# A change to a kernel

A Trainium2 kernel in raw Bass. Each change is traced through the code before it is run; then its result is given, and at the end why.

## The inputs

From the reference program:

~~~python
D_MODEL = 1024
BATCH = 1
SEQ = 256
DEPTH = 2
N_MIXERS = 2
N_META = 16
D_FF = 2816
CONV_WIDTH = 3
HEAD_DIM = 64
V_DIM = 2 * HEAD_DIM
N_HEADS = D_MODEL // (2 * HEAD_DIM)
ROT_DIM = HEAD_DIM // 4
ROPE_THETA = 500000.0
Q_BLOCK = 128
FRONT_PAD = Q_BLOCK - N_META
N_CONV_LAYERS = (DEPTH + N_MIXERS - 1) // N_MIXERS
N_ATTN_LAYERS = DEPTH // N_MIXERS
NORM_EPS = 1e-6
SUBLN_EPS = 1e-5
NEG_INF = -1e30
DEPTH_2 = 1
HEAD_DIM_2 = 128
DSA_HEADS = 4
MOBA_HEADS = 4
IDX_HEADS = 8
IDX_DIM = 64
DSA_TOPK_MAX = 256
MOBA_BLOCK = 256
MOBA_TOPK = 3
D_FF_2 = -(-8 * D_MODEL // 768) * 256
ROPE_THETA_2 = 10000.0
EPS = 1e-6
NEG = -1e30
DSA_Q_BLOCK = 128
MOBA_Q_BLOCK = 32
DSA_W = DSA_HEADS * HEAD_DIM_2
MOBA_W = MOBA_HEADS * HEAD_DIM_2
IN_SIZES = (DSA_W, DSA_W, DSA_W, IDX_HEADS * IDX_DIM, IDX_DIM, IDX_HEADS,
            MOBA_W, MOBA_W, MOBA_W, D_MODEL, D_MODEL)
IN_W = sum(IN_SIZES)
N_MOD = 6
_drawn_inputs = setup_inputs
def setup_inputs(seed=0):
    out = dict(first_inputs(seed))
    for name, value in second_inputs(seed + 1).items():
        if name != "x":
            out[name + "_2"] = value
    return out
def setup_inputs(seed=0):
    import zlib
    import numpy as np
    out = dict(_drawn_inputs(seed))
    spreads = {}
    factors = {'attn_subln_g': 4.648,
     'ln_ffn2': 3.121,
     'b_mod_2': 3.16,
     'g_mix_norm_2': 8.0,
     'g_ffn_norm_2': 6.875,
     'g_q_dsa_2': 8.0,
     'g_k_dsa_2': 8.0,
     'g_q_moba_2': 8.0,
     'g_k_moba_2': 8.0}
    for name, (base, spread) in spreads.items():
        noise = np.random.default_rng([zlib.crc32(name.encode()), seed]).standard_normal(out[name].shape)
        drawn = base * np.exp(spread * noise) if base else spread * noise
        out[name] = __import__('jax').numpy.asarray(drawn.astype(out[name].dtype))
    for name, factor in factors.items():
        out[name] = (out[name] * factor).astype(out[name].dtype)
    return out
~~~

## The kernel

This version passes the check below. Parts that the changes do not touch are left out, as marked.

~~~python
import math
from contextlib import ExitStack
import numpy as np
import concourse.bass as bass
from concourse import mybir
F32, F32R, BF16 = mybir.dt.float32, mybir.dt.float32r, mybir.dt.bfloat16
ACT = mybir.ActivationFunctionType
ALU = mybir.AluOpType
AX = mybir.AxisListType
P = 128
D = 1024
KT = D // P
SEQ, META = 256, 16
TOK = SEQ + META
FF = 2816
FT = FF // P
UNIT = 2048
RING = 4
# ... lines 19 to 41 left out
class Stage:
    def __init__(self, plan, name, units, tiles, tokens, k_outer, quad_banks=False, tail=False):
        self.name, self.units, self.tiles, self.T = name, units, tiles, tokens
# ... lines 45 to 57 left out
        for n in range(units):
            if k_outer:
# ... lines 60 to 64 left out
            if last:
                done += 8 if k_outer else GROUP
# ... lines 67 to 74 left out
def build(nc, w_units, mod_units, x_in, vectors, constants, tables2, out):
    ctx = ExitStack()
    with ctx:
# ... lines 78 to 82 left out
        stages = {}
        def stage(name, key, units, tiles, tokens, k_outer, quad=False):
            stages[key] = Stage(plan, name, units, tiles, tokens, k_outer, quad,
                                tail=k_outer and key not in ("br_dsa", "br_moba"))
        for layer in range(2):
            stage("gate_up", ("up", 2 * layer), 22, 44, TOK, False)
            stage("down", ("down", 2 * layer), 11, 8, TOK, True)
            if layer == 0:
# ... lines 91 to 93 left out
                stage("down", ("down", 1), 11, 8, TOK, True)
            else:
# ... lines 96 to 98 left out
                stage("down", ("down", 3), 11, 8, SEQ, True)
# ... lines 100 to 104 left out
        stage("down", ("down", 4), 11, 8, SEQ, True)
        n_units = plan["u"]
        assert n_units % RING == 0
        S0, I0, E0, A0, X0 = {}, {}, {}, {}, {}
        silus = given = events = a_tiles = x_tiles = 0
        for key, n_silu, n_event, n_tiles, x in (
                (("up", 0), 11, 11, FT, 8), ("conv_in", 0, 4, 8, 8), (("up", 1), 11, 11, FT, 8),
                (("up", 2), 11, 11, FT, 8), ("qkv", 0, 4, 8, 8), (("up", 3), 11, 11, FT, 8),
                ("w_in", 0, 2, 8, 8), ("br", 0, 4, 8, 0), (("up", 4), 11, 11, FT, 8)):
            S0[key], I0[key], E0[key], A0[key], X0[key] = silus, given, events, a_tiles, x_tiles
# ... lines 115 to 117 left out
        a_bytes = FT * TOK * 4
        mod_bytes = 8 * 256 * 4
        acc_bytes = MOD_PER * 256 * 4
        arena_at = -(-nc.sbuf_base // 32) * 32
        sb("arena", [P, (2 * a_bytes + mod_bytes + acc_bytes + 64) // 4])
        def at(name, offset, shape, dt=F32):
# ... lines 124 to 132 stand in the diff
        v1 = at("v1", free2, [P, 3, HEADS1, P])
        o1 = at("o1", 2 * a_bytes, [P, HEADS1, SEQ])
        KB = 1024
        qkv2 = {n: at(n, i * 4 * KB, [P, 4, SEQ]) for i, n in enumerate(("q_a", "k_a"))}
        v_a = at("v_a", 8 * KB, [P, 2, HEADS2, P])
        qkv2["q_b"] = at("q_b", 16 * KB, [P, 4, SEQ])
        qkv2["k_b"] = at("k_b", 20 * KB, [P, 4, SEQ])
        v_b = at("v_b", 24 * KB, [P, 2, HEADS2, P])
        v2_T = at("v2_T", 12 * KB, [P, 4, SEQ])
        qi = at("qi", 28 * KB, [P, 4, SEQ])
        gates = at("gates", 32 * KB, [P, 16, SEQ])
        work1 = at("work1", 48 * KB, [P, 4, SEQ])
        work2 = at("work2", 52 * KB, [P, 4, SEQ])
        tab = at("tab", 56 * KB, [P, 4, SEQ])
        o2_hi = at("o2_hi", 0, [P, 8, SEQ], F32R)
        o2_lo = at("o2_lo", 8 * KB, [P, 8, SEQ], F32R)
        z_hi = at("z_hi", 16 * KB, [P, 8, SEQ], F32R)
        z_lo = at("z_lo", 24 * KB, [P, 8, SEQ], F32R)
        raw = sb("raw_weights", [P, RING, UNIT])
# ... lines 152 to 159 stand in the diff
        norm_at = -(-nc.sbuf_base // 32) * 32
        sb("norm_area", [P, 5 * TOK])
        def norm_part(name, offset, shape, dt=F32):
            return nc.alloc_sbuf_tensor_at(name, shape, dt, offset=norm_at + offset)
# ... lines 164 to 177 left out
        silu_c = sb("silu_c", [P, KT])
# ... lines 179 to 190 left out
        ps = ctx.enter_context(nc.psum_tensor("ps", [P, 8, 512], F32))
        raw_loaded = [sem(f"raw_loaded{i}") for i in range(RING)]
# ... lines 193 to 195 left out
        S = {n: sem(n) for n in (
            "hi_ready", "lo_ready", "weights_used", "tile_done", "tile_evicted",
            "x_hi_ready", "x_ready", "act_in_ready", "a_hi_ready", "a_ready", "silu_done",
# ... lines 199 to 220 left out
        def _(sp):
            sp.dma_start(vec[:, :], vectors).then_inc(vectors_loaded, 16)
            sp.dma_start(h[:, :, :], x_in).then_inc(h_loaded, 16)
            for s in range(RING):
                sp.dma_start(raw[:, s, :], w_units[s]).then_inc(raw_loaded[s], 16)
            with sp.Fori(1, n_units // RING) as i:
                for s in range(RING):
                    sp.wait_ge(S["lo_ready"], RING * i + (s - RING + 1))
                    sp.dma_start(raw[:, s, :], w_units[RING * i + s]).then_inc(raw_loaded[s], 16)
            sp.wait_ge(out_stored, 16 * KT)
        @block.gpsimd
        def _(gp):
# ... lines 233 to 235 left out
            for u in range(MOD_UNITS):
                if u:
                    gp.wait_ge(S["mod_used"], u)
                if u == 3 * MOD_PER:
                    gp.wait_ge(S["a_ready"], A0["up", 3])
# ... lines 241 to 244 left out
        def _(pe):
            c = Count()
            def three_pass(dst, slot, col, hi, lo, start, stop):
                wh, wl = w_hi[:, slot, col:col + P], w_lo[:, slot, col:col + P]
                pe.matmul(dst, wh, hi, start=start, stop=False)
                pe.matmul(dst, wh, lo, start=False, stop=False)
                return pe.matmul(dst, wl, hi, start=False, stop=stop)
# ... lines 252 to 259 left out
            def group(st, g, xs, i=0, x_base=None, bank_busy=None, between=None):
                for half in range(2):
                    u = st.u0 + 2 * g + half + (1 if st.name == "w_in" else 0)
                    pe.wait_ge(S["lo_ready"], u + 1 + 4 * i)
                    for kk in range(4):
                        k = 4 * half + kk
                        if x_base is not None:
                            pe.wait_ge(S["x_ready"], x_base + k + 1)
                        for m in range(GROUP):
                            t = st.t0 + GROUP * g + m + (4 if st.name == "w_in" else 0)
                            if k == 0:
                                wait_bank(st, t, 8 * i)
                                if bank_busy is not None:
                                    bank_busy(m)
                            ins = three_pass(ps[:, st.bank(t), 0:st.T], u % RING, (kk * GROUP + m) * P,
                                             xs[0][:, k, 0:st.T], xs[1][:, k, 0:st.T], k == 0, k == KT - 1)
                            if k == KT - 1:
                                ins.then_inc(S["tile_done"], 1)
                        if between is not None:
                            for job in between.get(k, ()):
                                job()
                    if half == 0:
                        ins.then_inc(S["weights_used"], 1)
            def slab(st, xs, a_base, n, kk, tiles):
                u, k = st.u0 + n, 2 * n + kk
                pe.wait_ge(S["lo_ready"], u + 1)
                pe.wait_ge(S["a_ready"], a_base + k + 1)
                for m in tiles:
                    three_pass(ps[:, st.bank(st.t0 + m), 0:st.T], u % RING, (kk * 8 + m) * P,
                               xs[0][:, k, 0:st.T], xs[1][:, k, 0:st.T], k == 0, False)
            def k_outer(st, xs, a_base, done=(), done_units=0, busy=None):
                for n in range(st.units):
                    u = st.u0 + n
                    pe.wait_ge(S["lo_ready"], u + 1)
                    last = n == st.units - 1
                    order = [(kk, m) for kk in range(2) for m in range(8)]
                    if last:
                        order = [(kk, m) for m in range(8) for kk in range(2)]
                    if n < done_units:
                        order = [(kk, m) for kk, m in order if m not in done]
                    for kk, m in order:
                        k = 2 * n + kk
                        if m == 0:
                            pe.wait_ge(S["a_ready"], a_base + k + 1)
                        if k == 0:
                            wait_bank(st, st.t0 + m)
                            if busy is not None and m in busy:
                                busy[m]()
                        ins = three_pass(ps[:, st.bank(st.t0 + m), 0:st.T], u % RING, (kk * 8 + m) * P,
                                         xs[0][:, k, 0:st.T], xs[1][:, k, 0:st.T], k == 0, k == 2 * st.units - 1)
                        if k == 2 * st.units - 1:
                            ins.then_inc(S["tile_done"], 1)
                    if not last:
                        ins.then_inc(S["weights_used"], 1)
# ... lines 314 to 336 left out
            def mod_sums(part, bank):
                pe.wait_ge(S["mod_used"], MOD_PER * (part + 1))
# ... lines 339 to 342 left out
            def wait_side(part, m=None):
                if part is not None and m in (None, 2):
                    pe.wait_ge(S["mod_evicted"], part + 1)
                if m in (None, 3):
                    pe.wait_ge(S["rstd_kept"], c.now("rstd_kept"))
# ... lines 348 to 350 left out
            def group_0(st, x_base, part=None):
                between = {KT - 2: [lambda: column_sums(st.T, side_bank(st))]}
                if part is not None:
                    between[3] = [lambda: mod_sums(part, mod_bank(st))]
# ... lines 355 to 378 stand in the diff
            stats(TOK, side_bank(conv))
            first_groups(conv, X0["conv_in"], 0)
            with pe.Fori(0, 2) as i:
                group(conv, 2, (x_hi, x_lo), i)
                group(conv, 3, (x_hi, x_lo), i)
            k_outer(stages["conv_out"], (a_hi, a_lo), A0["conv_in"])
            stats(TOK, side_bank(stages["up", 1]))
            gate_up(1, X0["up", 1])
            k_outer(stages["down", 1], (a_hi, a_lo), A0["up", 1])
            stats(TOK, side_bank(stages["up", 2]))
            gate_up(2, X0["up", 2], 1)
            k_outer(stages["down", 2], (a_hi, a_lo), A0["up", 2])
# ... lines 391 to 428 left out
            def turn_p(s):
# ... lines 430 to 432 left out
                for w, at_key in enumerate((0, META, META + P)[:s % 2 + 2]):
                    ins = pe.transpose(ps[:, 6, w * P:(w + 1) * P], pair_b[:, 0, at_key:at_key + P], ident)
# ... lines 435 to 453 left out
            def head_spread(heads, banks):
                pe.wait_ge(S["head_columns"], c.now("head_sums"))
                for h, bank in zip(heads, (b for b in banks for _ in range(2))):
# ... lines 457 to 471 left out
            xs = (x_hi, x_lo)
# ... lines 473 to 475 left out
            group(qkv, 1, xs, between={
# ... lines 477 to 479 left out
            group(qkv, 2, xs, between={
# ... lines 481 to 486 left out
            group(qkv, 3, xs, between={
# ... lines 488 to 491 left out
            group(qkv, 4, xs, between={
# ... lines 493 to 498 left out
            group(qkv, 5, xs, between={
# ... lines 500 to 509 left out
            rot(3, 1, bank=5)
            values(11)
            rot(3, 3)
            pe.wait_ge(S["rotation_read"], 15)
# ... lines 514 to 520 stand in the diff
            for s in range(12, 16):
                if s < 15:
                    scores(s + 1)
                turn_p(s)
# ... lines 525 to 536 left out
            subln_spread(1, bank=6)
            pe.wait_ge(S["o_evicted"], 16)
            last_reads = {m: (lambda n: lambda: pe.wait_ge(S["act_in_ready"], I0["qkv"] + n))(n)
                          for m in range(8) for bank, n in ((7, 3), (6, 4)) if attn_out.bank(attn_out.t0 + m) == bank}
# ... lines 541 to 547 stand in the diff
            stats(SEQ, 7, evict=False)
            def small_group():
                u = w_in.u0
                pe.wait_ge(S["lo_ready"], u + 1)
                for k in range(KT):
                    pe.wait_ge(S["x_ready"], X0["w_in"] + k + 1)
# ... lines 554 to 561 stand in the diff
                for name, n in (("v_stored", c.now("turned")), ("rotation_read", c.now("rotated")),
                                ("head_std", c.now("head_sums")), ("normed_heads", c.now("head_spread") - 4),
                                ("o_evicted", c.now("pv_done"))):
                    if n:
# ... lines 566 to 582 left out
            def idx_scores(r):
                qt, heads = ((0, range(8)), (1, range(4)), (1, range(4, 8)))[r]
# ... lines 585 to 588 left out
                for b, i in enumerate(heads):
# ... lines 590 to 627 left out
            def turn_p2(s):
# ... lines 629 to 631 left out
                for comp in range(2):
                    for kt in range(n):
                        col = (comp * n + kt) * P
                        ins = pe.transpose(ps[:, 6, col:col + P], pair_b[:, comp, kt * P:(kt + 1) * P], ident)
# ... lines 636 to 646 left out
                                        pT2[:, comp * n + kt, :], start=kt == 0, stop=kt == n - 1)
                ins.then_inc(S["pv_done"], 1)
                c.up("pv_done")
            def qk_jobs(name):
# ... lines 651 to 656 stand in the diff
                3: [lambda: idx_scores(0)], 6: [lambda: idx_scores(1)]})
            group(w_in, 2, xs, between={
                0: [lambda: turn_v(0, 0)], 1: [lambda: turn_v(0, 1)], 2: [lambda: idx_scores(2)]})
            group(w_in, 3, xs, between=qk_jobs("q_a"))
            group(w_in, 4, xs, between=qk_jobs("k_a"))
            group(w_in, 5, xs, between={
# ... lines 663 to 666 left out
            group(w_in, 6, xs, between={
# ... lines 668 to 672 left out
            group(w_in, 7, xs, between=qk_jobs("k_b"))
            group(w_in, 8, xs, between={
# ... lines 675 to 678 left out
            group(w_in, 9, xs, between={1: [lambda: turn_p2(7)], 2: [lambda: values2(7)]})
            group(w_in, 10, xs)
            bank7_free()
            k_outer(stages["br_dsa"], (o2_hi, o2_lo), A0["w_in"])
            k_outer(stages["br_moba"], (o2_hi[:, 4:8, :], o2_lo[:, 4:8, :]), A0["w_in"] + 4)
# ... lines 684 to 690 stand in the diff
            nxt = [0]
            def chain(ins):
                ins.then_inc(S["vec_chain"], 1)
                dve.wait_ge(S["vec_chain"], c.up("vec_chain"))
            def low_part(u, i=0):
                dve.wait_ge(S["hi_ready"], u + 1 + 4 * i)
                dve.tensor_tensor(w_lo[:, u % RING, :], raw[:, u % RING, :], w_hi[:, u % RING, :].bitcast(F32),
                                  ALU.subtract).then_inc(S["lo_ready"], 1)
# ... lines 699 to 706 left out
            def low_half():
# ... lines 708 to 712 left out
                ins = dve.tensor_tensor(w_lo[:, u % RING, cols], raw[:, u % RING, cols],
                                        w_hi[:, u % RING, cols].bitcast(F32), ALU.subtract)
# ... lines 715 to 719 left out
            def gated_eviction(n, g, i=0):
# ... lines 721 to 723 left out
                gate, up = pair_a[:, :, 0:T], pair_b[:, :, 0:T]
                if A0["up", n] + g > 0:
                    dve.wait_ge(S["a_ready"], A0["up", n] + 2 * g + 4 * i)
                dve.wait_ge(S["tile_done"], t + 2 + 8 * i)
                if n < 4:
                    dve.tensor_tensor(gate, ps[:, b:b + 2, 0:T], bcast(rstd, T), ALU.mult).then_inc(S["tile_evicted"], 2)
# ... lines 730 to 732 left out
                if n < 4:
                    dve.tensor_tensor(up, ps[:, b + 2:b + 4, 0:T], bcast(rstd, T), ALU.mult).then_inc(S["tile_evicted"], 2)
                else:
                    dve.tensor_copy(up, ps[:, b + 2:b + 4, 0:T]).then_inc(S["tile_evicted"], 2)
                dve.wait_ge(S["tile_evicted"], st.evicted(t + 4) + 8 * i)
                dve.wait_ge(S["silu_done"], S0["up", n] + g + 1 + 2 * i)
# ... lines 739 to 745 stand in the diff
                    split_to(st.u0 + 2 * g + 5)
                    gated_eviction(n, g)
                split_to(st.u0 + 9)
                with dve.Fori(0, 4) as i:
# ... lines 750 to 758 left out
            def mod_part(part):
                for n in range(MOD_PER):
                    dve.wait_ge(mod_loaded, 16 * (MOD_PER * part + n + 1))
                    if part == 0 and n == 0:
                        dve.wait_ge(S["silu_c_ready"], 1)
                    elif n == 0:
                        dve.wait_ge(S["mod_psum"], part)
                    acc = mod_acc[:, n, :]
                    chain(dve.tensor_scalar(acc, mod_w[:, 0, :], silu_c[:, 0:1], None, ALU.mult))
                    for j in range(1, 8):
                        ins = dve.scalar_tensor_tensor(acc, mod_w[:, j, :], silu_c[:, j:j + 1], acc, ALU.mult, ALU.add)
# ... lines 770 to 773 left out
            def mod_evict(part, bank):
                cols = slice(2 * MOD_PER * part, 2 * MOD_PER * (part + 1))
                dve.wait_ge(S["mod_psum"], part + 1)
                dve.tensor_tensor(mod[:, cols], ps[:, bank, 288:288 + 2 * MOD_PER],
                                  vec[:, V_BMOD + 2 * MOD_PER * part:V_BMOD + 2 * MOD_PER * (part + 1)],
                                  ALU.add).then_inc(S["mod_evicted"], 1)
            def down(n, mod_work=iter(())):
                st = stages["down", n]
# ... lines 782 to 797 left out
            def root(T, between=None):
# ... lines 799 to 801 left out
                if between is not None:
                    between()
                dve.wait_ge(S["rstd_spread"], c.up("rstd_spread"))
            def tail(st, gain, nx, next_gain, shift=None, normed=True, part=None):
                T = st.T
                off = TOK - T
                split_to(nx.u0 + 1)
                if normed:
# ... lines 810 to 813 left out
                    root(T, between=lambda: low_half())
                update_and_prepare(T, off, gain, next_gain, shift, normed, nx, spread=ps[:, side_bank(nx), :], part=part,
                                   src=None if normed else st)
            def second_gains(part):
                mod_evict(part, 6)
# ... lines 819 to 823 left out
                for w in range(2):
                    chain(dve.tensor_tensor(gain2[:, 8 * w:8 * w + 8], gain2[:, 8 * w:8 * w + 8],
                                            vec[:, V_GMIX + 8 * w:V_GMIX + 8 * w + 8], ALU.mult))
            def update_and_prepare(T, off, gain, next_gain, shift, normed, nx, update=True, spread=None, part=None, src=None, between=None):
# ... lines 828 to 833 stand in the diff
                            if m >= 2:
                                dve.wait_ge(S["h_ready"], n_h + m - 1)
                            dve.tensor_tensor(pair_a[:, m % 2, 0:T], f[:, m, 0:T], spread[:, 0:T], ALU.mult)\
                               .then_inc(S["vec_chain"], 1)
                            c.up("vec_chain")
                    k = m - 1
                    if update and 0 <= k < 8:
# ... lines 841 to 846 left out
                        dve.scalar_tensor_tensor(h[:, k, off:off + T], scaled, gain[:, k:k + 1], h[:, k, off:off + T],
                                                 ALU.mult, ALU.add).then_inc(S["h_ready"], 1)
                    k = m - 2
# ... lines 850 to 857 stand in the diff
                        between[m]()
                if update:
                    c.up("h_ready", 8)
# ... lines 861 to 865 left out
                if part is not None:
                    second_gains(part)
                else:
                    low_half()
                root(T, between=low_half)
                for m in range(8 + 2):
                    if m < 8:
                        dve.tensor_tensor(f[:, m, 0:T], h[:, m, off:off + T], spread[:, 0:T], ALU.mult)\
# ... lines 874 to 876 left out
                    if 0 <= k < 8:
                        dve.wait_ge(S["vec_chain"], c.now("vec_chain") - (1 if m < 8 else 0))
                        dve.tensor_scalar(f[:, k, 0:T], f[:, k, 0:T], next_gain[:, k:k + 1], shift[:, k:k + 1],
                                          ALU.mult, ALU.add).then_inc(S["full_ready"], 1)
# ... lines 881 to 887 stand in the diff
                if deferred:
                    root(nx.T, between=lambda: split_to(nx.u0 + 5))
                    dve.tensor_copy(rstd[:, 0:nx.T], ps[:, side_bank(nx), 0:nx.T]).then_inc(S["rstd_kept"], 1)
                    if part is not None:
                        mod_evict(part, 6 if nx.quad else nx.bank(nx.t0 + 6))
# ... lines 893 to 902 left out
            for n in range(4):
                dve.tensor_scalar(g_out[:, 8 * n:8 * n + 8], ln(n // 2, 1 + 4 * (n % 2)), 0.5, None, ALU.mult)
            dve.tensor_scalar(g_out[:, 48:49], vec[:, V_SUB:V_SUB + 1], 1.0 - LAMBDA_INIT, None, ALU.mult)
            dve.tensor_tensor(lam[:, 0:2], vec[:, V_LAM:V_LAM + 4:2], vec[:, V_LAM + 1:V_LAM + 4:2], ALU.mult)
            dve.wait_ge(h_loaded, 16)
            update_and_prepare(TOK, 0, None, ln(0, 0), None, False, stages["up", 0], update=False,
                               between={5: lambda: split_to(1)})
# ... lines 910 to 916 left out
            chain(dve.tensor_tensor(lam[:, 4:5], lam[:, 2:3], lam[:, 3:4], ALU.subtract))
# ... lines 918 to 920 left out
            down(0, mod_part(0))
            conv = stages["conv_in"]
            tail(stages["down", 0], g_out[:, 0:8], conv, ln(0, 2))
            before_evictions(conv, part=0)
            for g in range(6):
# ... lines 926 to 928 left out
                if g < 4:
                    for q, dst in enumerate((pair_a, pair_b)):
                        dve.wait_ge(S["tile_done"], t + 2 + 2 * q)
                        dve.tensor_tensor(dst[:, :, :], ps[:, b + 2 * q:b + 2 * q + 2, 0:TOK], bcast(rstd, TOK),
                                          ALU.mult).then_inc(S["tile_evicted"], 2)
                    dve.wait_ge(S["tile_evicted"], conv.evicted(t + 4))
                    chain(dve.tensor_tensor(pair_a[:, :, :], pair_a[:, :, :], pair_b[:, :, :], ALU.mult))
                    taps = [V_CONV + 8 * j + 2 * g for j in range(3)]
                    for back in range(3):
                        for m in range(2):
                            y, w = f[:, 2 * g + m, back:TOK], vec[:, taps[2 - back] + m:taps[2 - back] + m + 1]
                            if back == 0:
                                ins = dve.tensor_scalar(y, pair_a[:, m, :], w, None, ALU.mult)
                            else:
                                ins = dve.scalar_tensor_tensor(y, pair_a[:, m, 0:TOK - back], w, y, ALU.mult, ALU.add)
# ... lines 944 to 948 left out
                else:
                    for q, dst in enumerate((pair_a, pair_b)):
# ... lines 951 to 953 left out
                        if g == 5:
                            dve.wait_ge(S["a_ready"], A0["conv_in"] + 2 * q + 2)
                        dve.tensor_tensor(dst[:, :, :], ps[:, b + 2 * q:b + 2 * q + 2, 0:TOK], bcast(rstd, TOK),
                                          ALU.mult).then_inc(S["tile_evicted"], 2)
                        dve.wait_ge(S["tile_evicted"], conv.evicted(t + 2 + 2 * q))
                        dve.tensor_tensor(dst[:, :, :], dst[:, :, :], f[:, k:k + 2, :], ALU.mult)\
                           .then_inc(S["act_in_ready"], 1)
                    for q, src in enumerate((pair_a, pair_b)):
                        k = 4 * (g - 4) + 2 * q
                        dve.wait_ge(S["a_hi_ready"], E0["conv_in"] + 2 * (g - 4) + q + 1)
                        dve.tensor_tensor(a_lo[:, k:k + 2, :], src[:, :, :], a_hi[:, k:k + 2, :].bitcast(F32),
                                          ALU.subtract).then_inc(S["a_ready"], 2)
# ... lines 966 to 968 left out
            down(1, mod_part(1))
            up2 = stages["up", 2]
            tail(stages["down", 1], g_out[:, 8:16], up2, ln(1, 0))
            before_evictions(up2, part=1)
            gate_up(2)
            down(2, mod_part(2))
            qkv = stages["qkv"]
            tail(stages["down", 2], g_out[:, 16:24], qkv, ln(1, 2))
            before_evictions(qkv, part=2)
            def evict4(st, g, dst, T, scaled):
                t = st.t0 + GROUP * g + (4 if st.name == "w_in" else 0)
                for m in (0, 2):
                    dve.wait_ge(S["tile_done"], t + m + 2)
                    if scaled:
                        ins = dve.tensor_tensor(dst[:, m:m + 2, :], ps[:, m:m + 2, 0:T], bcast(rstd, T), ALU.mult)
# ... lines 984 to 987 left out
            def maxima(n, scale):
# ... lines 989 to 993 left out
                dve.tensor_scalar(col[:, 2:4], col[:, 0:2], -scale, None, ALU.mult).then_inc(S["max_ready"], 1)
# ... lines 995 to 1003 left out
            def combine(s):
                n = META + P * (s % 2 + 1)
                col = factors()
                chain(dve.tensor_scalar(pair_a[:, 1, 0:n], pair_a[:, 1, 0:n], col[:, 7:8], lam[:, 5:6], ALU.mult, ALU.mult))
                if s:
                    dve.wait_ge(S["p_turned"], s)
                dve.scalar_tensor_tensor(pair_b[:, 0, 0:n], pair_a[:, 0, 0:n], col[:, 6:7], pair_a[:, 1, 0:n],
                                         ALU.mult, ALU.subtract).then_inc(S["weights_ready"], 1)
                c.up("p_turned")
            def rope(g, m, bank=7):
                x, turned = qk1[:, g % 2, m, :], f[:, 4 + m, :]
                dve.wait_ge(S["rotated"], c.up("rotated"))
                dve.tensor_tensor(turned, ps[:, bank, 0:TOK], sin1, ALU.mult).then_inc(S["rotation_read"], 1)
                dve.tensor_tensor(x, x, cos1, ALU.mult).then_inc(S["vec_chain"], 1)
# ... lines 1018 to 1023 left out
            def subln(r, bank=7):
                x = o1[:, 2 * r:2 * r + 2, :].rearrange("p a n -> p (a n)")
                dve.wait_ge(S["head_spread"], c.up("head_spread"))
                dve.scalar_tensor_tensor(x, x, g_out[:, 48:49], ps[:, bank, :], ALU.mult, ALU.mult)\
                   .then_inc(S["act_in_ready"], 1)
# ... lines 1029 to 1035 stand in the diff
            evict_qk(0)
            low_half()
            rope(0, 0)
            low_half()
# ... lines 1040 to 1122 left out
            down(3, mod_part(3))
            w_in = stages["w_in"]
            tail(stages["down", 3], g_out[:, 24:32], w_in, gain2[:, 0:8], shift=mod[:, 0:8], part=3)
            def rotation(dst, which, x, r=None):
# ... lines 1127 to 1134 left out
                ins = dve.tensor_tensor(dst, swapped, sin, ALU.mult)
                if r is None:
                    for qt in range(2):
                        ins = dve.tensor_scalar(wi[:, qt, :], ps[:, 7, SEQ + qt * P:SEQ + qt * P + 8], IDX_SCALE,
                                                None, ALU.mult)
                ins.then_inc(S["rotation_read"], 1)
                dve.tensor_tensor(x, x, cos, ALU.mult).then_inc(S["vec_chain"], 1)
# ... lines 1142 to 1145 left out
            def idx_add(r):
                qt, heads = ((0, range(8)), (1, range(4)), (1, range(4, 8)))[r]
# ... lines 1148 to 1150 left out
                for b, i in enumerate(heads):
                    before = mask[:, META + P - P * qt:META + P - P * qt + n] if i == 0 else score[:, qt, 0:n]
                    at_col = 512 * (i % 2) + b // 2 * n
                    ins = dve.scalar_tensor_tensor(score[:, qt, 0:n], src[:, at_col:at_col + n], wi[:, qt, i:i + 1], before,
                                                   ALU.mult, ALU.add)
                    if i < heads[-1]:
# ... lines 1157 to 1164 left out
            def select(qt):
                n = P * (qt + 1)
                x = score[:, qt, 0:n]
                chain(dve.tensor_scalar(x, x, TAKEN / 2, NEG, ALU.is_gt, ALU.mult))
                dve.tensor_tensor(sel[:, qt, 0:n], x, mask[:, META + P - P * qt:META + P - P * qt + n],
                                  ALU.add).then_inc(S["sel_ready"], 1)
            def qk_norm(n, name, r):
                x = qkv2[name][:, 2 * r:2 * r + 2, :].rearrange("p a n -> p (a n)")
                dve.wait_ge(S["head_spread"], c.up("head_spread"))
                dve.scalar_tensor_tensor(x, x, vec[:, V_GQK + n:V_GQK + n + 1], ps[:, 7, :], ALU.mult, ALU.mult)\
# ... lines 1175 to 1178 left out
            def normalise(s):
# ... lines 1180 to 1182 left out
                for comp in range(2):
                    ins = dve.tensor_scalar(pair_b[:, comp, 0:n], pair_a[:, comp, 0:n], col[:, 6 + comp:7 + comp],
                                            None, ALU.mult)
# ... lines 1186 to 1283 left out
            for which in range(2):
                heads = slice(4 * which, 4 * which + 4)
                dve.wait_ge(S["a_hi_ready"], E0["w_in"] + which + 1)
                dve.tensor_tensor(o2_lo[:, heads, :], f[:, heads, 0:SEQ], o2_hi[:, heads, :].bitcast(F32),
                                  ALU.subtract).then_inc(S["a_ready"], 4)
# ... lines 1289 to 1292 left out
            for m in range(0, 8, 2):
                t = dsa.t0 + m
                dve.wait_ge(S["tile_done"], t + 2)
                dve.tensor_tensor(gates[:, m:m + 2, :], ps[:, t % 8:t % 8 + 2, 0:SEQ], gates[:, m:m + 2, :],
                                  ALU.mult).then_inc(S["tile_evicted"], 2)
            split_to(end_of(moba) + 2)
            for n in range(4 + 2):
                if n < 4:
# ... lines 1301 to 1303 left out
                    dve.tensor_tensor(gates[:, 8 + m:10 + m, :], ps[:, t % 8:t % 8 + 2, 0:SEQ], gates[:, 8 + m:10 + m, :],
                                      ALU.mult).then_inc(S["tile_evicted"], 2)
# ... lines 1306 to 1310 left out
                if n >= 2:
                    m = 2 * (n - 2)
                    dve.wait_ge(S["a_hi_ready"], E0["br"] + n - 2 + 1)
                    dve.tensor_tensor(z_lo[:, m:m + 2, :], gates[:, m:m + 2, :], z_hi[:, m:m + 2, :].bitcast(F32),
                                      ALU.subtract).then_inc(S["a_ready"], 2)
# ... lines 1316 to 1318 left out
            down(4)
            last = stages["down", 4]
            for m in range(8):
                dve.wait_ge(S["tile_done"], last.t0 + m + 1)
                dve.scalar_tensor_tensor(h[:, m, META:TOK], ps[:, last.bank(last.t0 + m), 0:SEQ], mod[:, 40 + m:41 + m],
                                         h[:, m, META:TOK], ALU.mult, ALU.add).then_inc(S["h_ready"], 1)
        @block.scalar
        def _(act):
            c = Count()
            nxt = [0]
            def high_part(u, i=0):
                act.wait_ge(raw_loaded[u % RING], 16 * (u // RING + 1) + 16 * i)
                if u >= RING:
                    name, n = used_by[u - RING]
                    act.wait_ge(S[name], n + (8 if name == "tile_done" else 2) * i)
                act.activation(w_hi[:, u % RING, :], raw[:, u % RING, :], ACT.Copy).then_inc(S["hi_ready"], 1)
# ... lines 1335 to 1337 left out
                    nxt[0] += 1
            def gated(n, g, i=0):
                st = stages["up", n]
                T, t = st.T, st.t0 + GROUP * g
# ... lines 1342 to 1348 stand in the diff
                for g in range(2):
                    split_to(st.u0 + 2 * g + 5)
                    gated(n, g)
                split_to(st.u0 + 9)
# ... lines 1353 to 1371 left out
            def tail(st, nx, next_gain, full=False, normed=True, bank=None):
                T = st.T
                off = TOK - T
                split_to(nx.u0 + 2)
                act.activation(eps[:, 2:3], eps[:, 0:1], ACT.Sqrt)
                if normed:
                    for m in range(8):
# ... lines 1379 to 1381 left out
                        act.activation(f[:, m, 0:T], sums, ACT.Copy).then_inc(S["f_ready"], 1)
# ... lines 1383 to 1385 left out
                prepare(T, off, next_gain, full, bank)
            def prepare(T, off, next_gain, full, bank, update=True, split_after=None):
                for m in range(8):
# ... lines 1389 to 1395 stand in the diff
                        split_to(1)
                c.up("sq_used", 6)
                if full:
# ... lines 1399 to 1405 stand in the diff
            def ln(layer, which):
                at_col = V_LN + 8 * (6 * layer + which)
                return vec[:, at_col:at_col + 8]
# ... lines 1409 to 1420 left out
            tail(stages["down", 0], conv, ln(0, 2), bank=side_bank(conv))
            before_evictions(conv, side_bank(conv))
            for g in range(6):
                split_to(conv.u0 + 2 * g + 5)
                if g >= 4:
                    for q, src in enumerate((pair_a, pair_b)):
                        k = 4 * (g - 4) + 2 * q
                        act.wait_ge(S["act_in_ready"], I0["conv_in"] + 2 * (g - 4) + q + 1)
                        act.activation(a_hi[:, k:k + 2, :], src[:, :, :], ACT.Copy).then_inc(S["a_hi_ready"], 1)
# ... lines 1430 to 1433 left out
            tail(stages["down", 1], up2, ln(1, 0), bank=side_bank(up2))
            before_evictions(up2, side_bank(up2))
            gate_up(2)
            tail(stages["down", 2], qkv, ln(1, 2), bank=7)
# ... lines 1438 to 1450 left out
            def store_p(s):
                w = s % 2 + 2
                act.wait_ge(S["p_turned"], c.up("p_turned"))
                act.activation(pT1[:, 0:w, :], ps[:, 6, 0:w * P].rearrange("p (w n) -> p w n", w=w), ACT.Copy)\
                   .then_inc(S["pT_ready"], 1)
            def store_o(s):
                head, cols = s // 2, slice(P * (s % 2), P * (s % 2) + P)
                act.wait_ge(S["pv_done"], s + 1)
                act.activation(o1[:, head, cols], ps[:, 6, 3 * P:4 * P], ACT.Copy).then_inc(S["o_evicted"], 1)
# ... lines 1460 to 1462 left out
            def store_v(n):
                g, w = n // 3, n % 3
                act.wait_ge(S["turned"], n + 1)
                act.activation(v1[:, w, 4 * g:4 * g + 4, :], ps[:, 7, :].rearrange("p (a n) -> p a n", a=4),
                               ACT.Copy).then_inc(S["v_stored"], 1)
# ... lines 1468 to 1470 left out
                    act.wait_ge(S["head_columns"], 1)
                act.activation(head_col[:, 0:8], ps[:, 7, 0:8], ACT.Sqrt,
                               bias=eps[:, 1:2], scale=1.0 / P).then_inc(S["head_std"], 1)
# ... lines 1474 to 1480 stand in the diff
            split()
            split()
            exps(0)
# ... lines 1484 to 1547 left out
            tail(stages["down", 3], w_in, None, full=True, bank=7)
            def qk_squares(group, name):
                act.wait_ge(S["tile_evicted"], w_in.evicted(w_in.t0 + GROUP * (group + 2)))
# ... lines 1551 to 1562 left out
            def store_v2(n):
                act.wait_ge(S["turned"], 6 + n + 1)
                act.activation((v_a, v_b)[n // 2][:, n % 2, :, :], ps[:, 7, :].rearrange("p (a n) -> p a n", a=4),
                               ACT.Copy).then_inc(S["v_stored"], 1)
            def exps2(s):
                soften(P * (s % 2 + 1), P ** -0.5)
            def store_p2(s):
                w = 2 * (s % 2 + 1)
                act.wait_ge(S["p_turned"], c.up("p_turned"))
                act.activation(pT2[:, 0:w, :], ps[:, 6, 0:w * P].rearrange("p (w n) -> p w n", w=w), ACT.Copy)\
                   .then_inc(S["pT_ready"], 1)
            def store_o2(s):
# ... lines 1575 to 1577 left out
                act.activation(f[:, head:head + 2, cols], ps[:, 7, 0:2 * P].rearrange("p (a n) -> p a n", a=2), ACT.Copy)\
                   .then_inc(S["o_evicted"], 1)
            def branch_hi(which):
                heads = slice(4 * which, 4 * which + 4)
                act.wait_ge(S["o_evicted"], 16 + 4 * which + 4)
                act.activation(o2_hi[:, heads, :], f[:, heads, 0:SEQ], ACT.Copy).then_inc(S["a_hi_ready"], 1)
# ... lines 1584 to 1593 left out
            for n, (group, name) in enumerate(((2, "q_a"), (3, "k_a"))):
                split()
                qk_squares(group, name)
# ... lines 1597 to 1649 left out
            for m in range(0, 8, 2):
                act.wait_ge(S["act_in_ready"], I0["br"] + m // 2 + 1)
                act.activation(z_hi[:, m:m + 2, :], gates[:, m:m + 2, :], ACT.Copy).then_inc(S["a_hi_ready"], 1)
# ... lines 1653 to 1658 left out
            for m in range(KT):
                act.wait_ge(S["h_ready"], n_h + m + 1)
                act.dma_start(out[:, m, :], h[:, m, META:TOK]).then_inc(out_stored, 16)
def _constants():
# ... lines 1663 to 1676 left out
    def table(tokens, dim, theta, block):
# ... lines 1678 to 1681 left out
        for b in range(0, P, block):
            for part in range(2):
                cos[b + part * half:b + (part + 1) * half] = np.cos(ang)
                sin[b + part * half:b + (part + 1) * half] = np.sin(ang)
# ... lines 1686 to 1690 left out
def _layout(a):
# ... lines 1692 to 1696 left out
    def k_outer(w):
        return w.reshape(-1, 2, P, D).transpose(0, 2, 1, 3).reshape(-1, P, UNIT)
    def gate_up(w):
        return grouped(pairs(w, [s for g in range(FT // 2) for s in (256 * g, FF + 256 * g)]))
    units = []
    for i in range(2):
        units += [gate_up(a["ffn1_w_gu"][i]), k_outer(a["ffn1_w_down"][i])]
        if i == 0:
            w = a["conv_w_in"][0]
            units += [grouped(np.concatenate([pairs(w, [s for g in range(4) for s in (D + 256 * g, 2 * D + 256 * g)]),
                                              w[:, 0:D]], axis=1)),
                      k_outer(a["conv_w_out"][0])]
        else:
            w = a["attn_w_qkv"][0]
            v = 2 * D
            units += [grouped(pairs(w, [0, D, v, v + 256, 256, D + 256, 512, D + 512, v + 512, v + 768, 768, D + 768])),
                      k_outer(a["attn_w_o"][0])]
        units += [gate_up(a["ffn2_w_gu"][i]), k_outer(a["ffn2_w_down"][i])]
# ... lines 1715 to 1717 left out
    units.append(small.reshape(KT, P, 256).transpose(1, 0, 2).reshape(1, P, UNIT))
    starts = (1536, 1024, 0, 512, 3144, 2120, 2632, 3656, 4168, 4680, 5192)
    units.append(grouped(np.concatenate([w[:, s:s + 512] for s in starts], axis=1)))
    units += [k_outer(a["w_br_dsa_2"][0]), k_outer(a["w_br_moba_2"][0]), k_outer(a["w_out_2"][0]),
              gate_up(a["w_gate_up_2"][0]), k_outer(a["w_down_2"][0])]
    mod_units = a["w_mod_2"][0].reshape(P, 8, MOD_UNITS, 256).transpose(2, 0, 1, 3)
    x = np.concatenate([a["meta_tokens"], a["x"][0]], axis=0).reshape(TOK, KT, P).transpose(2, 1, 0)
# ... lines 1725 to 1736 left out
def kernel(**inputs):
# ... lines 1738 to 1745 left out
    out = nc.dram_tensor("out", (P, KT, SEQ), F32, kind="ExternalOutput").ap()
# ... lines 1747 to 1750 left out
~~~

## The check

Each version is built for the chip and then run in the instruction-level simulator with its race detector on. The run must end, and the outputs must be finite and agree with the reference within bounds. A version can fail by a data race, a semaphore race, a deadlock, NaN or inf, wrong values, a read of memory that it has not written, or a refusal by the build. The simulator fills memory that was never written with NaN and refuses most reads of bytes that still belong to an earlier tile. The race detector takes semaphore waits and drains, with what follows from them, as order. Queue order serves between TensorE's matmuls and transposes, except in the row-tile case below; on another engine it does not order a compute instruction's write after an earlier compute instruction's read, whatever the distance. It also counts as data races, when nothing orders them, two engines on one PSUM bank and 32-partition quadrant, reads included; two matmuls from different row tiles of one tiling mode into one bank and quadrant; and two Pool instructions in which different Q7 cores both read or both write the same 16 partitions, the cores being counted from each operand's start partition. A wait on an engine's compute instruction covers its earlier compute instructions. Most reads of SBUF or PSUM bytes last written under another tensor's name are refused, padding included.

## Change 1, to the kernel above

~~~diff
--- before.py
+++ after.py
@@ -124,9 +124,12 @@
             return nc.alloc_sbuf_tensor_at(name, shape, dt, offset=arena_at + offset)
         a_hi = at("a_hi", 0, [P, FT, TOK], F32R)
         a_lo = at("a_lo", a_bytes, [P, FT, TOK], F32R)
+        a_hi_s = at("a_hi_s", 0, [P, FT, SEQ], F32R)
+        a_lo_s = at("a_lo_s", 24 * 1024, [P, FT, SEQ], F32R)
+        a_of = {TOK: (a_hi, a_lo), SEQ: (a_hi_s, a_lo_s)}
         mod_w = at("mod_w", 2 * a_bytes, [P, 8, 256])
         mod_acc = at("mod_acc", 2 * a_bytes + mod_bytes, [P, MOD_PER, 256])
-        free1, free2 = 8 * TOK * 4, a_bytes + 8 * TOK * 4
+        free1, free2 = 8 * TOK * 4, 32 * 1024
         v1_T = at("v1_T", free1, [P, 4, TOK])
         qk1 = at("qk1", free1 + 4 * TOK * 4, [P, 2, 4, TOK])
         pT1 = at("pT1", free1 + 12 * TOK * 4, [P, 3, P])
@@ -152,8 +155,12 @@
         w_hi = sb("w_hi", [P, RING, UNIT], F32R)
         w_lo = sb("w_lo", [P, RING, UNIT], F32R)
         h = sb("h", [P, KT, TOK])
+        x_at = -(-nc.sbuf_base // 32) * 32
         x_hi = sb("x_hi", [P, KT, TOK], F32R)
         x_lo = sb("x_lo", [P, KT, TOK], F32R)
+        x_hi_s = nc.alloc_sbuf_tensor_at("x_hi_s", [P, KT, SEQ], F32R, offset=x_at)
+        x_lo_s = nc.alloc_sbuf_tensor_at("x_lo_s", [P, KT, SEQ], F32R, offset=x_at + KT * SEQ * 4)
+        x_of = {TOK: (x_hi, x_lo), SEQ: (x_hi_s, x_lo_s)}
         f = sb("f", [P, KT, TOK])
         pair_a = sb("pair_a", [P, 2, TOK])
         pair_b = sb("pair_b", [P, 2, TOK])
@@ -355,24 +362,24 @@
                 if st.u0 == 0:
                     between[5] = [lambda: lambda_sums()]
                     between[6] = [lambda: pe.wait_ge(S["lam_exp"], 1)] + between[6]
-                group(st, 0, (x_hi, x_lo), x_base=x_base, between=between)
+                group(st, 0, x_of[st.T], x_base=x_base, between=between)
             def first_groups(st, x_base, part=None):
                 bank = side_bank(st)
                 group_0(st, x_base, part)
                 spread(st.T, bank)
                 c.up("rstd_kept")
-                group(st, 1, (x_hi, x_lo), bank_busy=lambda m: wait_side(part, m))
+                group(st, 1, x_of[st.T], bank_busy=lambda m: wait_side(part, m))
             def gate_up(n, x_base, part=None, deferred=True):
                 st = stages["up", n]
                 if deferred:
                     first_groups(st, x_base, part)
                 else:
-                    group(st, 0, (x_hi, x_lo), x_base=x_base)
-                    group(st, 1, (x_hi, x_lo), bank_busy=lambda m: wait_side(part, m))
+                    group(st, 0, x_of[st.T], x_base=x_base)
+                    group(st, 1, x_of[st.T], bank_busy=lambda m: wait_side(part, m))
                 with pe.Fori(0, 4) as i:
-                    group(st, 2, (x_hi, x_lo), i)
-                    group(st, 3, (x_hi, x_lo), i)
-                group(st, 10, (x_hi, x_lo))
+                    group(st, 2, x_of[st.T], i)
+                    group(st, 3, x_of[st.T], i)
+                group(st, 10, x_of[st.T])
             gate_up(0, 0)
             k_outer(stages["down", 0], (a_hi, a_lo), A0["up", 0])
             conv = stages["conv_in"]
@@ -514,7 +521,7 @@
             scores(12)
             attn_out = stages["attn_out"]
             early = [m for m in range(8) if attn_out.bank(attn_out.t0 + m) < 4]
-            a_in = (a_hi, a_lo)
+            a_in = a_of[SEQ]
             def early_slab(k):
                 slab(attn_out, a_in, A0["qkv"], k // 2, k % 2, early)
             pe.wait_ge(S["tile_evicted"], attn_out.evicted(attn_out.t0))
@@ -541,7 +548,7 @@
             k_outer(attn_out, a_in, A0["qkv"], done=early, done_units=2, busy=last_reads)
             stats(SEQ, side_bank(stages["up", 3]))
             gate_up(3, X0["up", 3])
-            k_outer(stages["down", 3], (a_hi, a_lo), A0["up", 3])
+            k_outer(stages["down", 3], a_of[SEQ], A0["up", 3])
             w_in = stages["w_in"]
             stats(SEQ, 7)
             mod_sums(3, 6)
@@ -554,8 +561,8 @@
                     for m in range(2):
                         if k == 0:
                             wait_bank(w_in, w_in.t0 + m)
-                        ins = three_pass(ps[:, m, 0:SEQ], u % RING, (k * 2 + m) * P, x_hi[:, k, 0:SEQ],
-                                         x_lo[:, k, 0:SEQ], k == 0, k == KT - 1)
+                        ins = three_pass(ps[:, m, 0:SEQ], u % RING, (k * 2 + m) * P, x_hi_s[:, k, :],
+                                         x_lo_s[:, k, :], k == 0, k == KT - 1)
                         if k == KT - 1:
                             ins.then_inc(S["tile_done"], 2)
             def bank7_free():
@@ -651,6 +658,7 @@
                 return {0: [lambda: qk_sums()], 2: [lambda: qk_spread(0)], 3: [lambda: qk_spread(1)],
                         4: [lambda: qk_rotate(name, 0)], 5: [lambda: qk_rotate(name, 1)]}
             small_group()
+            xs = x_of[SEQ]
             group(w_in, 0, xs, between={1: [lambda: key_and_weights()]})
             group(w_in, 1, xs, between={
                 0: [lambda: rotate_qi(0)], 1: [lambda: rotate_qi(1)],
@@ -684,7 +692,7 @@
             k_outer(stages["w_out"], (z_hi, z_lo), A0["br"])
             stats(SEQ, side_bank(stages["up", 4]), evict=False)
             gate_up(4, X0["up", 4], deferred=False)
-            k_outer(stages["down", 4], (a_hi, a_lo), A0["up", 4])
+            k_outer(stages["down", 4], a_of[SEQ], A0["up", 4])
         @block.vector
         def _(dve):
             c = Count()
@@ -739,7 +747,8 @@
                 dve.tensor_tensor(up, gate, up, ALU.mult).then_inc(S["act_in_ready"], 1)
                 dve.wait_ge(S["a_hi_ready"], e + 1 + 2 * i)
                 k = bass.ds(2 * g + 4 * i, 2)
-                dve.tensor_tensor(a_lo[:, k, 0:T], up, a_hi[:, k, 0:T].bitcast(F32), ALU.subtract).then_inc(S["a_ready"], 2)
+                hi, lo = a_of[T]
+                dve.tensor_tensor(lo[:, k, 0:T], up, hi[:, k, 0:T].bitcast(F32), ALU.subtract).then_inc(S["a_ready"], 2)
             def gate_up(n):
                 st = stages["up", n]
                 for g in range(2):
@@ -828,6 +837,7 @@
                 n_h = c.now("h_ready")
                 n_v = c.now("vec_chain")
                 deferred = shift is None
+                hi, lo = x_of[T]
                 for m in range(8 + 2):
                     if update and m < 8:
                         if normed:
@@ -850,8 +860,8 @@
                     if k >= 0 and nx is not None:
                         if deferred:
                             dve.wait_ge(S["x_hi_ready"], c.up("x_hi_ready"))
-                            dve.scalar_tensor_tensor(x_lo[:, k, 0:T], h[:, k, off:off + T], next_gain[:, k:k + 1],
-                                                     x_hi[:, k, 0:T].bitcast(F32), ALU.mult, ALU.subtract)\
+                            dve.scalar_tensor_tensor(lo[:, k, 0:T], h[:, k, off:off + T], next_gain[:, k:k + 1],
+                                                     hi[:, k, 0:T].bitcast(F32), ALU.mult, ALU.subtract)\
                                .then_inc(S["x_ready"], 1)
                         add_square(k, T)
                     if between is not None and m in between:
@@ -881,7 +891,7 @@
                     k = m - 2
                     if k >= 0:
                         dve.wait_ge(S["x_hi_ready"], c.up("x_hi_ready"))
-                        dve.tensor_tensor(x_lo[:, k, 0:T], f[:, k, 0:T], x_hi[:, k, 0:T].bitcast(F32),
+                        dve.tensor_tensor(lo[:, k, 0:T], f[:, k, 0:T], hi[:, k, 0:T].bitcast(F32),
                                           ALU.subtract).then_inc(S["x_ready"], 1)
             def before_evictions(nx, deferred=True, part=None):
                 split_to(nx.u0 + 4)
@@ -1029,7 +1039,7 @@
             def subln_lo(r):
                 heads = slice(2 * r, 2 * r + 2)
                 dve.wait_ge(S["a_hi_ready"], E0["qkv"] + r + 1)
-                dve.tensor_tensor(a_lo[:, heads, 0:SEQ], o1[:, heads, :], a_hi[:, heads, 0:SEQ].bitcast(F32),
+                dve.tensor_tensor(a_lo_s[:, heads, :], o1[:, heads, :], a_hi_s[:, heads, :].bitcast(F32),
                                   ALU.subtract).then_inc(S["a_ready"], 2)
             def evict_qk(g):
                 evict4(qkv, QK_GROUP[g], qk1[:, g % 2, :, :], TOK, True)
@@ -1342,7 +1352,7 @@
                 act.wait_ge(S["tile_evicted"], st.evicted(t + 2) + 8 * i)
                 act.activation(pair_a[:, :, 0:T], pair_a[:, :, 0:T], ACT.Silu).then_inc(S["silu_done"], 1)
                 act.wait_ge(S["act_in_ready"], I0["up", n] + g + 1 + 2 * i)
-                act.activation(a_hi[:, bass.ds(2 * g + 4 * i, 2), 0:T], pair_b[:, :, 0:T], ACT.Copy)\
+                act.activation(a_of[T][0][:, bass.ds(2 * g + 4 * i, 2), 0:T], pair_b[:, :, 0:T], ACT.Copy)\
                    .then_inc(S["a_hi_ready"], 1)
             def gate_up(n):
                 st = stages["up", n]
@@ -1389,7 +1399,7 @@
                     if update:
                         act.wait_ge(S["h_ready"], c.up("h_ready"))
                     if not full:
-                        act.activation(x_hi[:, m, 0:T], h[:, m, off:off + T], ACT.Identity,
+                        act.activation(x_of[T][0][:, m, 0:T], h[:, m, off:off + T], ACT.Identity,
                                        scale=next_gain[:, m:m + 1]).then_inc(S["x_hi_ready"], 1)
                     square(m, h[:, m, off:off + T], T)
                     if m == split_after:
@@ -1399,7 +1409,7 @@
                     root(T, bank)
                     for m in range(8):
                         act.wait_ge(S["full_ready"], c.up("full_ready"))
-                        act.activation(x_hi[:, m, 0:T], f[:, m, 0:T], ACT.Copy).then_inc(S["x_hi_ready"], 1)
+                        act.activation(x_of[T][0][:, m, 0:T], f[:, m, 0:T], ACT.Copy).then_inc(S["x_hi_ready"], 1)
             def before_evictions(nx, bank):
                 split_to(nx.u0 + 5)
                 root(nx.T, bank)
@@ -1474,7 +1484,7 @@
             def subln_hi(r):
                 heads = slice(2 * r, 2 * r + 2)
                 act.wait_ge(S["act_in_ready"], I0["qkv"] + r + 1)
-                act.activation(a_hi[:, heads, 0:SEQ], o1[:, heads, :], ACT.Copy).then_inc(S["a_hi_ready"], 1)
+                act.activation(a_hi_s[:, heads, :], o1[:, heads, :], ACT.Copy).then_inc(S["a_hi_ready"], 1)
             def split():
                 split_to(nxt[0] + 1)
             split()
~~~

### Trace

1. The hunks, in order.
- Arena: adds `a_hi_s` (offset 0), `a_lo_s` (24 KiB) and `a_of`; `free2` becomes 32 KiB, which moves `v1`.
- X area: adds `x_hi_s`, `x_lo_s` and `x_of` over `x_hi` and `x_lo`.
- PE `group_0`, `first_groups`, `gate_up`: operands come from `x_of[st.T]`.
- PE `a_in` becomes `a_of[SEQ]`; `down 3` and `down 4` read `a_of[SEQ]`.
- PE `small_group` reads `x_hi_s`/`x_lo_s`; `xs = x_of[SEQ]` is set before `group(w_in, 0)`.
- DVE `gated_eviction`, both loops of `update_and_prepare`, and `subln_lo` write through the selected pair.
- ACT `gated`, both loops of `prepare`, and `subln_hi` write through the selected pair.
- No semaphore, PSUM bank or count changes.

2. Arena bytes. TOK = 272, so `a_bytes` = 22·272·4 = 23936 and `2 * a_bytes` = 47872. `a_hi_s` is 22·256·4 = 22528 bytes, 0 to 22528. `a_lo_s` is 24576 to 47104. The two are disjoint, and both end below `mod_w` and `o1` at 47872. The 32-byte alignment of both offsets holds.

3. Attention layout. `free1` = 8704. `v1_T` is 8704 to 13056, `qk1` 13056 to 21760, and `pT1` 21760 to 23296. `v1` is 3·8·128·4 = 12288 bytes with the eight heads of D_MODEL 1024, now 32768 to 45056. Does `subln_hi` or `subln_lo` hit live data? For r = 0, `a_hi_s[:, 0:2]` is 0 to 2048 and `a_lo_s[:, 0:2]` is 24576 to 26624. For r = 3, the ends are 8192 and 32768. The first is below 8704; the second meets `v1` exactly at its start without sharing a byte; 24576 is above `pT1`'s end. All four trips are clear of `v1_T`, `qk1`, `pT1` and `v1`.

4. Is the moved `v1` written before PE has finished `a_lo` of `down 2`? `store_v` waits on `turned`, whose transposes use qkv results. Those results need x tiles made in `tail(stages["down", 2], ...)`, which follows the evictions of down 2's tiles. The last `tile_done` covers all earlier PE reads. `v1` moves by 128 bytes inside the same dead region, so this order still serves it.

5. `subln_hi` overwrites bytes last held as `a_hi`, and `subln_lo` bytes of `a_lo`. Both depend on scores and values computed from qkv results, hence after down 2. PE reads `a_in` in `early_slab` for k up to 3 and in `k_outer` for k 0 to 7, after `pe.wait_ge(S["a_ready"], a_base + k + 1)`. The writers are `a_hi_s[:, heads, :]` and `a_lo_s[:, heads, :]`, the same names. The DVE subtraction reads `a_hi_s` after `dve.wait_ge(S["a_hi_ready"], E0["qkv"] + r + 1)`.

6. Stage `up 3`. g = 0 writes tiles 0,1 at 0 to 2048 and 24576 to 26624. A middle trip, g = 4, writes tiles 8,9: 8192 to 10240 over `v1_T`, and 32768 to 34816 over `v1`. g = 10 writes tiles 20,21: 20480 to 22528 over `qk1` and `pT1`, and 45056 to 47104. Are attention reads still pending? The x tiles of up 3 come after the attn_out update, which needs attn_out `tile_done`; PE reaches that after its scores and values, and ACT and DVE attention work precedes the `a_ready` it waited for. The new placement shifts tile 8 earlier than 8704, but tile 8 is written just as late.

7. Readers in `down 3` take `a_of[SEQ]`, k 0 to 21, columns 0:256. `gated` writes `a_of[T][0]` with T = `st.T`. The `down 3` stage is built with SEQ. The `up 3` stage line is left out, but its predecessor statistics use SEQ, and 256-wide operands existed before. A TOK up 3 would need a 272-wide x, while attn_out's operands are made from the SEQ-wide `o1`. `gated_eviction` uses `a_of[T]` for both its read and its write, so the pair agrees.

8. X area. `x_hi` is 8·272·4 = 8704 bytes, a multiple of 32. `x_hi_s` is x_at to +8192 and `x_lo_s` +8192 to +16384, inside the 17408 bytes of the two originals. New overlap: `x_lo_s[:, 0, :]` at +8192 to +9216 covers the last 512 bytes of `x_hi` tile 7 (+7616 to +8704). Does the DVE write race with old reads or the ACT write of `x_hi` tile 7?

9. The last PE read of `x_hi` tile 7 is qkv group 5. The first `x_lo_s[:, 0, :]` write is in the tail of attn_out, after DVE has waited for attn_out results; a wait on that PE instruction covers its earlier ones. DVE's own earlier read of `x_hi[:, 7]` incremented `x_ready`, which PE awaited before those matmuls, so the chain DVE to PE to DVE orders the write. The ACT write precedes that read through `x_hi_ready`. Queue order is not needed anywhere.

10. No TOK stage follows the first SEQ use, so the reverse overlap never arises. In later SEQ stages (w_in, up 4) tile k keeps its address between writers, and the hi and lo halves are disjoint.

11. Names. Up 3: ACT writes `x_of[T][0]`, DVE reads `hi` and writes `lo`, PE reads `x_of[st.T]`. w_in: the full path writes all eight `x_hi_s` and `x_lo_s` tiles; `small_group` waits `X0["w_in"] + k + 1` and reads them. Groups 0 to 10 use `xs`, rebound just after `small_group`; the qkv groups were already emitted with the old pair. Up 4 with `deferred=False` uses `x_of[st.T]` in groups 0 and 1 and in the loop.

12. Stage `up 4`. Its a writes cover `o2_hi`, `o2_lo`, `z_hi` (16 to 24 KiB), `z_lo` (24 to 32 KiB) and `gates` up to 46 KiB. PE finished w_out reads before its evictions made up 4's x. `z_lo`'s subtraction, the last reader of `gates`, precedes the w_out matmuls through `a_ready`.

13. Legality. The new tensors are F32R in SBUF, element aligned, with dim 0 as the partition dimension and unit inner steps. `bass.ds` indexes a 256-element stride inside 22 tiles: the maximum start is 6 + 12 = 18 in the loop. No SBUF is added, since all four are aliases. Whether `sb` places `x_hi` at the rounded base is unprinted, but the arena and `norm_area` rely on the same form.

14. Forecast: no fault is found. The riskiest new access is `x_lo_s[:, 0, :]` over the tail of `x_hi` tile 7, closed by DVE's wait for PE's `rstd_spread` in the tail of attn_out and PE's earlier `x_ready` waits. The exact meeting of `a_lo_s` tile 7 with `v1` at 32768 also holds. The version should pass; unprinted uses of the old names are the remaining doubt.

Verdict before the run: it passes the check (chance of passing: 88 in 100).

### Result

The version passed the check. It also gave the right result on a Trainium2 chip.

## Why change 1 passed

A near version failed with a data race:

~~~text
RaceCondition: Single-core race (core 0)
WRITE(a_lo_s_52) without proper synchronization with prior op READ(pT1_57) which is PE instruction #6363, but this WRITE is only synchronized with PE instructions through #6361.
Prior Instruction I-5291 :  PE Matmult out=[dt.float32@ps_set+3456:[[4096, 128], [1, 128]]] in=[dt.float32@pT1_57_set+128:[[384, 128], [1, 128]], dt.float32@v1_58_set+1792:[[3072, 128], [1, 128]]] start_tensor_calc=False stop_tensor_calc=True tile_size=(128, 128) tile_position=(0, 0)  update:S[pv_done]++1
[cut]
~~~

From that version to this one:

~~~diff
--- before.py
+++ after.py
@@ -126,9 +126,9 @@
         a_lo = at("a_lo", a_bytes, [P, FT, TOK], F32R)
         a_hi_s = at("a_hi_s", 0, [P, FT, SEQ], F32R)
-        a_lo_s = at("a_lo_s", FT * SEQ * 4, [P, FT, SEQ], F32R)
+        a_lo_s = at("a_lo_s", 24 * 1024, [P, FT, SEQ], F32R)
         a_of = {TOK: (a_hi, a_lo), SEQ: (a_hi_s, a_lo_s)}
         mod_w = at("mod_w", 2 * a_bytes, [P, 8, 256])
         mod_acc = at("mod_acc", 2 * a_bytes + mod_bytes, [P, MOD_PER, 256])
-        free1, free2 = 8 * TOK * 4, a_bytes + 8 * TOK * 4
+        free1, free2 = 8 * TOK * 4, 32 * 1024
         v1_T = at("v1_T", free1, [P, 4, TOK])
         qk1 = at("qk1", free1 + 4 * TOK * 4, [P, 2, 4, TOK])
~~~

The tightest place is the attention output written while later heads still run. `pT1` starts at 8704 + 12·272·4 = 21760 and ends at 23296; `v1` holds 12288 bytes. `subln_lo` writes tiles 0 to 7 of `a_lo_s`, 1024 bytes each, starting with pair 0 while PE still multiplies by `pT1`.

In the near version `FT * SEQ * 4` put `a_lo_s` at 22528. Its first pair covered 22528 to 24576, so it shared 768 bytes with `pT1`. The message names exactly this: a write of `a_lo_s` against a PE read of `pT1_57_set+128`, slot 1, bytes 22272 to 22784. That matmul reads `v1` at element 1792, which is window 1, head 6, and the write was ordered only through #6361, not #6363.

`24 * 1024` starts the tensor at 24576, 1280 bytes above `pT1`. Tile 7 then ends at 32768, and `free2` = `32 * 1024` starts `v1` there; the old 32640 would have shared 128 bytes. The rule comes from the message: a write over an earlier read by another engine needs a wait that covers it. Here the code needs none, because the bytes differ. In the kernel before the change, `a_lo` at 23936 also began above 23296 and its tile 7 ended at 32576, below 32640.

The trace in hindsight. The forecast was right. Step 3 decided it: it laid out `pT1` to 23296, `a_lo_s` from 24576 to 32768 and `v1` from 32768, and found "24576 is above `pT1`'s end". The near version's race is the same pair with that gap gone. Step 3 took eight heads without a printed `HEADS1`; the message's row of 3072 elements for `v1` agrees. Step 7 inferred the width of the `up 3` stage from its neighbours, since its line is left out, and step 13 took the placement by `sb` as given; the pass shows no fault from either. The doubt about unprinted uses of the old names, in step 14, is settled for this run by the pass.

To carry over. When an aliased tensor is repacked tighter in a hand-laid arena, add up in bytes its first and last tiles written early against each buffer another engine may still be reading, here `pT1` below and `v1` above.
